# Reordering of the attention, memory key/value and output-projection steps in the mixer across the tensor, scalar and vector engines

A Trainium2 kernel in raw Bass, reviewed for correctness before it was run.

## The reference

~~~python
import jax, jax.numpy as jnp
from jax import lax
import numpy as np
D_MODEL = 1024
BATCH = 1
SEQ = 256
DEPTH = 2
ATT_HEADS = 4
D_ATT = D_MODEL // 2
ATT_DV = D_ATT // ATT_HEADS
ATT_DK = ATT_DV // 2
CC_CH = D_MODEL // 4
CC_GROUPS = 4
CC_K = 31
SC_CH = D_MODEL // 4
SC_K = 3
D_MIX = D_ATT + CC_CH + SC_CH
Q_COLS = ATT_HEADS * 2 * ATT_DK
K_COLS = ATT_HEADS * 2 * ATT_DK
V_COLS = ATT_HEADS * ATT_DV
CC_COLS = 2 * CC_CH
SC_COLS = 3 * SC_CH
D_IN = Q_COLS + K_COLS + V_COLS + CC_COLS + SC_COLS
D_FF = ((8 * D_MODEL // 3 + 255) // 256) * 256
MEM_LEN = 256
XA_HEADS = 4
XA_HD = D_MODEL // XA_HEADS
Q_BLOCK = 128
EPS = 1e-6
kernel_name = "hymba_style_diffattn_conformer_shortconv_hybrid"
def rms_norm(x, g):
    xf = x.astype(jnp.float32)
    y = xf * lax.rsqrt(jnp.mean(xf * xf, axis=-1, keepdims=True) + EPS)
    return (y * g.astype(jnp.float32)).astype(x.dtype)
def layer_norm(x, g, b):
    xf = x.astype(jnp.float32)
    mu = jnp.mean(xf, axis=-1, keepdims=True)
    var = jnp.mean(jnp.square(xf - mu), axis=-1, keepdims=True)
    y = (xf - mu) * lax.rsqrt(var + EPS)
    return (y * g.astype(jnp.float32) + b.astype(jnp.float32)).astype(x.dtype)
def swiglu(h, w_gate, w_up, w_down):
    return (jax.nn.silu(h @ w_gate) * (h @ w_up)) @ w_down
def causal_depthwise_conv(u, w):
    k_w, c = w.shape
    return lax.conv_general_dilated(
        u, w[:, None, :].astype(u.dtype), window_strides=(1,), padding=[(k_w - 1, 0)],
        dimension_numbers=("NWC", "WIO", "NWC"), feature_group_count=c)
def diff_attention(q, k, v, lam, slopes):
    b, t = q.shape[0], q.shape[1]
    n_blocks = t // Q_BLOCK
    kpos = jnp.arange(t)
    scale = ATT_DK ** -0.5
    def block(i):
        start = i * Q_BLOCK
        qb = lax.dynamic_slice_in_dim(q, start, Q_BLOCK, axis=1)
        s = jnp.einsum("bqhcd,bkhcd->bhcqk", qb, k).astype(jnp.float32) * scale
        dist = (start + jnp.arange(Q_BLOCK))[:, None] - kpos[None, :]
        bias = -slopes[:, None, None] * dist.astype(jnp.float32)[None]
        s = jnp.where((dist >= 0)[None, None, None], s + bias[None, :, None], -jnp.inf)
        p = jax.nn.softmax(s, axis=-1)
        a = p[:, :, 0] - lam * p[:, :, 1]
        return jnp.einsum("bhqk,bkhd->bqhd", a.astype(v.dtype), v)
    out = lax.map(block, jnp.arange(n_blocks))
    return jnp.moveaxis(out, 0, 1).reshape(b, t, ATT_HEADS, ATT_DV)
def setup_inputs(seed: int = 0) -> dict:
    key = jax.random.key(seed)
    ks = iter(jax.random.split(key, 40))
    def nrm(shape, scale):
        return jax.random.normal(next(ks), shape, jnp.float32) * scale
    def gain(shape):
        return 1.0 + nrm(shape, 0.02)
    L, D, F = DEPTH, D_MODEL, D_FF
    return {
        "x": nrm((BATCH, SEQ, D), 1.0),
        "mem": nrm((BATCH, MEM_LEN, D), 1.0),
        "ffn1_norm": gain((L, D)),
        "ffn1_w_gate": nrm((L, D, F), D ** -0.5),
        "ffn1_w_up": nrm((L, D, F), D ** -0.5),
        "ffn1_w_down": nrm((L, F, D), F ** -0.5),
        "mix_norm": gain((L, D)),
        "w_in": nrm((L, D, D_IN), D ** -0.5),
        "lam_q1": nrm((L, ATT_DK), 0.1),
        "lam_k1": nrm((L, ATT_DK), 0.1),
        "lam_q2": nrm((L, ATT_DK), 0.1),
        "lam_k2": nrm((L, ATT_DK), 0.1),
        "diff_subln": gain((L, ATT_DV)),
        "cc_dw": nrm((L, CC_K, CC_CH), CC_K ** -0.5),
        "cc_dw_b": nrm((L, CC_CH), 0.01),
        "cc_ln_g": gain((L, CC_CH)),
        "cc_ln_b": nrm((L, CC_CH), 0.01),
        "sc_dw": nrm((L, SC_K, SC_CH), SC_K ** -0.5),
        "w_out": nrm((L, D_MIX, D), D_MIX ** -0.5),
        "xa_norm": gain((L, D)),
        "mem_norm": gain((L, D)),
        "xa_wq": nrm((L, D, XA_HEADS * XA_HD), D ** -0.5),
        "xa_wkv": nrm((L, D, 2 * XA_HEADS * XA_HD), D ** -0.5),
        "xa_wo": nrm((L, XA_HEADS * XA_HD, D), D ** -0.5),
        "ffn2_norm": gain((L, D)),
        "ffn2_w_gate": nrm((L, D, F), D ** -0.5),
        "ffn2_w_up": nrm((L, D, F), D ** -0.5),
        "ffn2_w_down": nrm((L, F, D), F ** -0.5),
        "final_norm": gain((D,)),
    }
def reference(x, mem, ffn1_norm, ffn1_w_gate, ffn1_w_up, ffn1_w_down, mix_norm, w_in,
              lam_q1, lam_k1, lam_q2, lam_k2, diff_subln, cc_dw, cc_dw_b, cc_ln_g, cc_ln_b,
              sc_dw, w_out, xa_norm, mem_norm, xa_wq, xa_wkv, xa_wo, ffn2_norm, ffn2_w_gate,
              ffn2_w_up, ffn2_w_down, final_norm):
    b, t, _ = x.shape
    slopes = 2.0 ** (-8.0 * jnp.arange(1, ATT_HEADS + 1, dtype=jnp.float32) / ATT_HEADS)
    for l in range(DEPTH):
        x = x + 0.5 * swiglu(rms_norm(x, ffn1_norm[l]), ffn1_w_gate[l], ffn1_w_up[l], ffn1_w_down[l])
        z = rms_norm(x, mix_norm[l]) @ w_in[l]
        zq, zk, zv, zc, zs = jnp.split(
            z, np.cumsum([Q_COLS, K_COLS, V_COLS, CC_COLS])[:].tolist(), axis=-1)
        lam_init = 0.8 - 0.6 * float(np.exp(-0.3 * l))
        lam = (jnp.exp(jnp.sum(lam_q1[l].astype(jnp.float32) * lam_k1[l].astype(jnp.float32)))
               - jnp.exp(jnp.sum(lam_q2[l].astype(jnp.float32) * lam_k2[l].astype(jnp.float32)))
               + lam_init)
        q = zq.reshape(b, t, ATT_HEADS, 2, ATT_DK)
        k = zk.reshape(b, t, ATT_HEADS, 2, ATT_DK)
        v = zv.reshape(b, t, ATT_HEADS, ATT_DV)
        o_att = diff_attention(q, k, v, lam, slopes)
        o_att = (rms_norm(o_att, diff_subln[l]) * (1.0 - lam_init)).reshape(b, t, D_ATT)
        ca, cg = jnp.split(zc, 2, axis=-1)
        u = ca * jax.nn.sigmoid(cg)
        u = causal_depthwise_conv(u, cc_dw[l]) + cc_dw_b[l]
        o_cc = jax.nn.silu(layer_norm(u, cc_ln_g[l], cc_ln_b[l]))
        gb, gc, hs = jnp.split(zs, 3, axis=-1)
        o_sc = gb * causal_depthwise_conv(gc * hs, sc_dw[l])
        x = x + jnp.concatenate([o_att, o_cc, o_sc], axis=-1) @ w_out[l]
        hq = (rms_norm(x, xa_norm[l]) @ xa_wq[l]).reshape(b, t, XA_HEADS, XA_HD)
        kv = rms_norm(mem, mem_norm[l]) @ xa_wkv[l]
        mk, mv = jnp.split(kv.reshape(b, MEM_LEN, 2, XA_HEADS, XA_HD), 2, axis=2)
        mk, mv = mk[:, :, 0], mv[:, :, 0]
        s = jnp.einsum("bqhd,bmhd->bhqm", hq, mk).astype(jnp.float32) * (XA_HD ** -0.5)
        p = jax.nn.softmax(s, axis=-1).astype(mv.dtype)
        o = jnp.einsum("bhqm,bmhd->bqhd", p, mv).reshape(b, t, XA_HEADS * XA_HD)
        x = x + o @ xa_wo[l]
        x = x + 0.5 * swiglu(rms_norm(x, ffn2_norm[l]), ffn2_w_gate[l], ffn2_w_up[l], ffn2_w_down[l])
    return rms_norm(x, final_norm)
_drawn_inputs = setup_inputs
def setup_inputs(seed=0):
    import zlib
    import numpy as np
    out = dict(_drawn_inputs(seed))
    spreads = {}
    factors = {'ffn1_norm': 3.739,
     'lam_q1': 3.103,
     'lam_k2': 2.801,
     'diff_subln': 4.854,
     'cc_dw_b': 7.347,
     'cc_ln_g': 6.607,
     'cc_ln_b': 8.0,
     'xa_norm': 8.0,
     'mem_norm': 8.0,
     'ffn2_norm': 6.05,
     'final_norm': 2.745}
    for name, (base, spread) in spreads.items():
        noise = np.random.default_rng([zlib.crc32(name.encode()), seed]).standard_normal(out[name].shape)
        drawn = base * np.exp(spread * noise) if base else spread * noise
        out[name] = __import__('jax').numpy.asarray(drawn.astype(out[name].dtype))
    for name, factor in factors.items():
        out[name] = (out[name] * factor).astype(out[name].dtype)
    return out
~~~

## The kernel before

This version passed the check below.

Parts that the change does not touch are left out, as marked.

~~~python
from contextlib import ExitStack
import concourse.bass as bass
from concourse import mybir
F32 = mybir.dt.float32
F32R = mybir.dt.float32r
BF16 = mybir.dt.bfloat16
ALU = mybir.AluOpType
ACT = mybir.ActivationFunctionType
AX_X = mybir.AxisListType.X
P = 128
EPS = 1e-6
NORMS = ("ffn1_norm", "mix_norm", "xa_norm", "ffn2_norm", "mem_norm")
D, T, L, F = 1024, 256, 2, 2816
HEADS, DK, DV = 4, 64, 128
CC, KC, KS = 256, 31, 3
XH, XD = 4, 256
KD = D // P
TT = T // P
N = 512
CF = P
STEPS = F // CF
LAST = STEPS - 1
BLOCK = 2048
RING = 3 * BLOCK
LOADS = 16
SLOTS_H = 4
OUT_ORDER = (3, 2, 0, 1)
AHEAD = 0
PIECES = ((0, 4),)
FFN_BLOCKS = 3 * STEPS
MIDDLE = 11 + 8 + 4 + 4 + 4
NB = 2 * FFN_BLOCKS + MIDDLE
NIN, NKV, NOUT, NQ, NO = 13, 8, 4, 6, 4
X_PARTS = ((0, 1), (1, 2), (2, 4), (4, 6), (6, 8))
# ... lines 35 to 63 left out
RING_BLOCKS = [((l,) + name, width) for l in range(L) for name, width in layer_blocks(l)]
INDEX = {name: i for i, (name, width) in enumerate(RING_BLOCKS)}
# ... lines 66 to 74 left out
PLACE, BEFORE = ring_places()
TRANSFERS = [2 if (name[1] == "q" and name[2] >= 4) or (name[1] == "in" and name[2] in (7, 8)) or (
# ... lines 77 to 79 left out
A_PAIR = (1, 0, 2, 3)
A_CC, A_SC, A_ATT = 0, 2, 4
C_GAIN = 0
C_SUB = C_GAIN + 8 * len(NORMS)
C_CCW = C_SUB + 1
C_CCB = C_CCW + 2 * KC
C_LNG = C_CCB + 2
C_LNB = C_LNG + 2
C_SCW = C_LNB + 2
C_LAM = C_SCW + 2 * KS
C_INIT = C_LAM + 4 * DK
C_REST = C_INIT + 1
NPAR = C_REST + 1
K_ID = 0
K_MEAN = K_ID + P
K_DIST = K_MEAN + P
NCONST = K_DIST + TT * T
MASKED = 1e30
# ... lines 98 to 107 left out
def hymba_kernel(nc, x_d, mem_d, memT_d, w_d, par_d, const_d, fin_d, out_d):
    ctx = ExitStack()
    with ctx:
        def sb(name, shape, dt=F32):
            return ctx.enter_context(nc.sbuf_tensor(name, shape, dt))
        def sem(name):
            return ctx.enter_context(nc.semaphore(name))
        def overlay(first, second):
            with nc.sbuf_tensor(*first) as early:
                pass
            return early, ctx.enter_context(nc.sbuf_tensor(*second))
        def signals(name, events):
            return Signals(sem(name), events)
        w_raw = sb("w_raw", [P, RING])
# ... lines 122 to 193 left out
        rsum = sb("rsum", [P, TT, HEADS])
        sso = sb("sso", [P, TT, HEADS])
        varo = sb("varo", [P, TT, HEADS])
        ro = sb("ro", [P, TT, HEADS])
        lam2 = sb("lam2", [P, 2])
        elam = sb("elam", [P, 2])
        lam = sb("lam", [P, 1])
        gsub = sb("gsub", [P, 1])
# ... lines 202 to 204 left out
        GG = ctx.enter_context(nc.psum_tensor("G", [P, 4, N], F32))
        G = [GG[:, i, :] for i in range(4)]
        DD = ctx.enter_context(nc.psum_tensor("D", [P, 4, N], F32))
        DB = [DD[:, i, :] for i in range(4)]
# ... lines 209 to 239 left out
        s_bc = sem("rinv_in_psum")
        s_rbc = sem("rinv_broadcast")
        s_tail = sem("tail_copied")
        s_sum = sem("gate_up_summed")
        s_gu = sem("gate_up_scaled")
        s_silu = sem("silu_ready")
        s_h = sem("h_ready")
        s_hhi = sem("hT_hi_ready")
        s_hlo = sem("hT_lo_ready")
        s_piece = sem("last_piece_summed")
        s_end = sem("last_x_updated")
        s_sqr = sem("last_squares_ready")
        s_bias = sem("last_bias_ready")
        s_root = sem("last_root_ready")
        s_recip = sem("last_rinv_ready")
        s_gained = sem("x_times_final_gain")
        s_fin = [sem(f"final_ready{i}") for i in range(4)]
        s_mhi = sem("mem_hi_ready")
        s_mlo = sem("mem_lo_ready")
        conv_pe = signals("conv_pe", ["uT", "sT", "gbT", "mean", "var"])
        conv_act = signals("conv_act", ["sig", "uT", "gbc", "sT", "gbT", "sc0", "acchi", "schi", "sqhi", "std",
                                        "cchi"])
        conv_dve = signals("conv_dve", ["u", "gch", "sc", "acc", "acclo", "sq", "sclo", "sqlo", "norm", "cclo"])
        att_pe = signals("att_pe", "kT0 kT1 S0 S1 S2 aT0 pv0 aT1 pv1 aT2 pv2 oT0 oT1".split())
        att_act = signals("att_act", ("q0 q1 k kT v elam exp0 kv0 kv1 aT0 exp1 kv2 o0 sso0 kv3 aT1 exp2 on0 kv4 aT2 o1 kv5 "
                                      "oT0 oT1").split())
        att_dve = signals("att_dve", ("lam2 qlo0 qlo1 klo max0 max1 lam a0 kvlo0 kvlo1 max2 a1 kvlo2 a2 kvlo3 kvlo4 sso1 kvlo5 on1 "
                                      "oT0 oT1").split())
        att_pool = signals("att_pool", ["bias", "ro0", "ro1"])
        xa_pe = signals("xa_pe", "q0 S0 S1 pT0 pT1 pv0 S2 pv1 S3 pT2 pT3 pv2 pv3".split())
        xa_act = signals("xa_act", "hq0 hq1 exp0 exp1 hq2 pT0 hq3 pT1 oT0 oT1 exp2 exp3 pT2 pT3 oT2 oT3".split())
        xa_dve = signals("xa_dve", "hq0 hq1 max0 p0 max1 p1 pT0 hq2 hq3 pT1 oT0 max2 oT1 p2 max3 p3 pT2 pT3 oT2 oT3".split())
        SCALE = DK ** -0.5
        XSCALE = XD ** -0.5
        GROUPS = ((0, 0, 4), (1, 0, 2), (1, 2, 2))
        SLOPES = [2.0 ** (-8.0 * (h + 1) / HEADS) for h in range(HEADS)]
        def part(i):
            return slice(PLACE[i], PLACE[i] + RING_BLOCKS[i][1])
        def heads(l, stage):
            return [i for i, ((bl, bs, n), _) in enumerate(RING_BLOCKS)
                    if (bl, bs) == (l, stage) and (n in (0, 1, 2, 3) if stage in ("in", "q") else n[0] == "gu" and n[1] < 2)]
        def after_ffn(l, f):
            return heads(l, "in") if f == 0 else heads(l + 1, "ffn1") if l + 1 < L else []
        def last_of(l, stage):
            n = {"ffn1": ("last",), "ffn2": ("last",), "out": NOUT - 1, "o": NO - 1}[stage]
            return INDEX[l, stage, n]
        LAST_STAGES = ("ffn1", "out", "o", "ffn2")
        FACTORS = (0.5, 1.0, 1.0, 0.5)
        ENDS = ((0, 0, N), (0, N, D), (1, 0, N), (1, N, D))
# ... lines 289 to 307 left out
        STORED = ((0, 0, N), (0, N, D), (1, 0, 3 * P), (1, 3 * P, D))
# ... lines 309 to 319 left out
        K_BANKS = (DD[:, 2:4, :], GG[:, 0:2, :])
        def pair(bank):
            return bank[:, :].rearrange("p (k t) -> p k t", k=2)
        HQ = (GG[:, 0:2, :], GG[:, 2:4, :], DD[:, 0:2, :], DD[:, 2:4, :])
        XA_S = G
        XA_PT = (G[2], G[3], G[0], G[1])
        XA_O = G
        S_BANKS = (DD[:, 0:2, :], GG[:, 0:2, :], GG[:, 2:4, :])
        Q_BANKS = (GG[:, 2:4, :], GG[:, 0:2, :])
        AT, PV = DB[0], DB[1]
        MEAN, VAR = G[2], G[3]
# ... lines 331 to 404 left out
        def _(pool):
# ... lines 406 to 430 left out
            for l in range(L):
# ... lines 432 to 446 left out
                for t in range(TT):
                    squares = (att_act, att_dve)[t]
                    pool.wait_ge(squares.sem, squares.at(l, f"sso{t}"))
                    nc.gpsimd.tensor_tensor(varo[:, t, :], sso[:, t, :], over_dv[:, 0:HEADS], ALU.mult)
                    pool.drain()
# ... lines 452 to 456 left out
        def _(act):
            A = nc.scalar.activation
# ... lines 459 to 465 left out
            def a_hi_part(q, ks):
                for k in ks:
# ... lines 468 to 470 left out
                    elif k >= 6:
                        act.wait_ge(s_alo, 8 * q + k - 1)
                    A(a_hi[:, k, :], xT(k, q), ACT.Copy, scale=gain(NORMS[q % 4], k)).then_inc(s_ahi, 1)
            def squares(q, n):
                for t in range(TT):
# ... lines 476 to 580 left out
            def mixer(l):
                def q_hi(ch):
                    act.wait_ge(s_blk, INDEX[l, "in", 0] + 8 + ch)
                    A(qk_hi[:, 2 * ch:2 * ch + 2, :], Q_BANKS[ch][:, :, 0:T], ACT.Copy
                      ).then_inc(att_act.sem, att_act.one(f"q{ch}"))
                norm_start(4 * l + 1)
                split(l, "in", 4)
# ... lines 588 to 623 left out
                for t in range(TT):
                    last = A(zqk[:, 1, t, :], G[2 + t][:, :], ACT.Copy, scale=rinv[:, t:t + 1])
                last.then_inc(att_act.sem, att_act.one("k"))
                split(l, "kv", 0)
                split(l, "kv", 1)
                for b in range(2):
                    act.wait_ge(att_pe.sem, att_pe.at(l, f"kT{b}"))
                    last = A(qk_hi[:, HEADS + 2 * b:HEADS + 2 * b + 2, :], pair(DB[1 + b]), ACT.Copy)
                last.then_inc(att_act.sem, att_act.one("kT"))
                act.wait_ge(s_blk, INDEX[l, "in", 0] + 13)
                for t in range(TT):
                    last = A(v_sb[:, t, :], G[t][:, :], ACT.Copy, scale=rinv[:, t:t + 1])
                last.then_inc(att_act.sem, att_act.one("v"))
                act.wait_ge(att_dve.sem, att_dve.at(l, "lam2"))
                A(elam[:, :], lam2[:, :], ACT.Exp).then_inc(att_act.sem, att_act.one("elam"))
                act.wait_ge(s_rmem, 1)
                def exp(g):
                    t, _, n = GROUPS[g]
                    W = P * (t + 1)
# ... lines 643 to 645 left out
                    for c in range(2):
                        for i in range(n):
                            w = slice(i * W, (i + 1) * W)
                            at = slice(c * n + i, c * n + i + 1)
                            last = A(e_pair[:, c, w], s_groups[g][:, c, w], ACT.Exp, scale=qscale[:, t:t + 1], bias=nmx[:, g, at],
                                     accum_out=den[:, at])
                    last.then_inc(att_act.sem, att_act.one(f"exp{g}"))
                def aT_copy(g):
                    act.wait_ge(att_pe.sem, att_pe.at(l, f"aT{g}"))
                    A(probT[:, :, :], AT[:, :].rearrange("p (k t) -> p k t", k=4), ACT.Copy
                      ).then_inc(att_act.sem, att_act.one(f"aT{g}"))
                def o_copy(t):
                    act.wait_ge(att_pe.sem, att_pe.at(l, ("pv0", "pv2")[t]))
                    for h in range(HEADS):
                        last = A(o_sb[:, h, :], PV[:, h * DV:(h + 1) * DV], ACT.Copy, scale=rsum[:, t, h:h + 1])
                    last.then_inc(att_act.sem, att_act.one(f"o{t}"))
                def k_hi(i):
                    act.wait_ge(s_blk, INDEX[l, "kv", 0] + i + 1)
                    A(kx_hi[:, 2 * i:2 * i + 2, :], K_BANKS[i % 2][:, :, 0:T], ACT.Copy
                      ).then_inc(att_act.sem, att_act.one(f"kv{i}"))
                def v_hi(ch):
                    act.wait_ge(s_blk, INDEX[l, "kv", 0] + 2 * ch + 2)
                    for b in range(2):
                        last = A(vx_hi[:, b, (ch - 2) * N:(ch - 1) * N], kv_banks(ch)[b][:, :], ACT.Copy,
                                 scale=rmem[:, b:b + 1])
                    last.then_inc(att_act.sem, att_act.one(f"kv{ch + 2}"))
                split(l, "kv", 2)
                exp(0)
                k_hi(0)
                split(l, "kv", 3)
                k_hi(1)
                aT_copy(0)
                exp(1)
                split(l, "kv", 4)
                k_hi(2)
                o_copy(0)
                act.drain()
                for h in range(HEADS):
                    last = A(on_sb[:, 0, h, :], o_sb[:, h, :], ACT.Square, accum_out=sso[:, 0, h:h + 1])
                last.then_inc(att_act.sem, att_act.one("sso0"))
                split(l, "kv", 5)
                k_hi(3)
                aT_copy(1)
                exp(2)
                act.wait_ge(conv_dve.sem, conv_dve.at(l, "acc"))
                A(a_hi[:, A_ATT:A_ATT + 2, :], acc[:, :, :], ACT.Copy).then_inc(conv_act.sem, conv_act.one("acchi"))
                split(l, "kv", 6)
                act.wait_ge(att_pool.sem, att_pool.at(l, "ro0"))
                for h in range(HEADS):
                    last = A(on_sb[:, 0, h, :], o_sb[:, h, :], ACT.Copy, scale=ro[:, 0, h:h + 1])
                last.then_inc(att_act.sem, att_act.one("on0"))
                split(l, "kv", 7)
                act.wait_ge(conv_dve.sem, conv_dve.at(l, "sc"))
                A(a_hi[:, A_SC:A_SC + 2, :], accs[:, :, :], ACT.Copy).then_inc(conv_act.sem, conv_act.one("schi"))
                act.wait_ge(conv_dve.sem, conv_dve.at(l, "sq"))
                A(a_hi[:, A_ATT + 2:, :], sq[:, :, :], ACT.Copy).then_inc(conv_act.sem, conv_act.one("sqhi"))
                v_hi(2)
                aT_copy(2)
                split(l, "out", 0)
                act.wait_ge(conv_pe.sem, conv_pe.at(l, "var"))
                A(std[:, :], VAR[:, 0:T], ACT.Sqrt, bias=eps[:, 0:1]).then_inc(conv_act.sem, conv_act.one("std"))
                split(l, "out", 1)
                o_copy(1)
                act.wait_ge(conv_dve.sem, conv_dve.at(l, "norm"))
                for c in range(2):
                    A(sq[:, c, :], acc[:, c, :], ACT.Silu, scale=col(C_LNG + c), bias=col(C_LNB + c))
                act.drain()
                A(a_hi[:, A_CC:A_CC + 2, :], sq[:, :, :], ACT.Copy).then_inc(conv_act.sem, conv_act.one("cchi"))
                v_hi(3)
                def o_hi(t):
                    act.wait_ge(att_pe.sem, att_pe.at(l, f"oT{t}"))
                    A(a_hi[:, A_ATT:, tok(t)], G[2 + t][:, :].rearrange("p (h t) -> p h t", h=HEADS), ACT.Copy,
                      scale=gsub[:, 0:1]).then_inc(att_act.sem, att_act.one(f"oT{t}"))
                split(l, "out", 2)
                o_hi(0)
# ... lines 721 to 726 left out
            def cross(l):
# ... lines 728 to 730 left out
                def hq_hi_part(h):
                    if h == 0:
                        act.wait_ge(xa_pe.sem, xa_pe.at(l, "q0"))
                    else:
                        act.wait_ge(s_blk, INDEX[l, "q", 0] + 3 + h)
                    A(hq_hi[:, 2 * h:2 * h + 2, :], HQ[h][:, :, 0:T], ACT.Copy).then_inc(xa_act.sem, xa_act.one(f"hq{h}"))
                def exp(h):
                    act.wait_ge(xa_dve.sem, xa_dve.at(l, f"max{h}"))
                    for t in range(TT):
                        last = A(e_sb[:, h % 2, t, :], s_sb[:, t, 0:T], ACT.Exp, bias=nmx[:, 0, 2 * (h % 2) + t:2 * (h % 2) + t + 1],
                                 accum_out=den[:, 2 * (h % 2) + t:2 * (h % 2) + t + 1])
                    last.then_inc(xa_act.sem, xa_act.one(f"exp{h}"))
                def pT_hi(h):
# ... lines 744 to 746 left out
                def oT_hi(h):
                    act.wait_ge(xa_pe.sem, xa_pe.at(l, f"pv{h}"))
                    A(a_hi[:, 2 * h:2 * h + 2, :], pair(XA_O[h]), ACT.Copy).then_inc(xa_act.sem, xa_act.one(f"oT{h}"))
                hq_hi_part(0)
                hq_hi_part(1)
# ... lines 752 to 806 left out
        def _(dve):
            V = nc.vector
# ... lines 809 to 814 left out
            def a_lo_part(q, ks):
                for k in ks:
                    dve.wait_ge(s_ahi, 8 * q + k + 1)
                    V.scalar_tensor_tensor(a_lo[:, k, :], xT(k, q), gain(NORMS[q % 4], k),
                                           a_hi[:, k, :].bitcast(F32), ALU.mult, ALU.subtract).then_inc(s_alo, 1)
            def x_update(n, factor):
                for t in range(TT):
# ... lines 822 to 834 left out
            def first_norm():
# ... lines 836 to 844 left out
                def first_tile_squares(n):
# ... lines 846 to 848 left out
                    V.scalar_tensor_tensor(on_sb[:, n, :, :].rearrange("p h d -> p (h d)"), xs, 1.0 / D, xs, ALU.mult, ALU.mult,
                                           accum_out=ssq[:, n, 0:1]).then_inc(s_first, 1)
                a_lo_part(0, range(1))
                part_of(0, 1)
# ... lines 853 to 948 left out
            def mixer(l):
# ... lines 950 to 959 left out
                if l == 0:
                    dve.wait_ge(s_rmem, 1)
                    for t in range(TT):
                        last = V.tensor_scalar(std[:, tok(t)], ident, rmem[:, t:t + 1], None, ALU.mult)
                    last.then_inc(s_mdiag, 1)
                dve.wait_ge(s_rinv, l * 4 + 2)
# ... lines 966 to 970 left out
                split(l, "in", 6)
                def taps(ks):
                    for n, j in enumerate(ks):
                        to = (acc, acc2)[j % 2]
                        for c in range(2):
# ... lines 976 to 979 left out
                            elif j == 1:
                                V.tensor_scalar(to[:, c, :], src, w, None, ALU.mult)
                            else:
                                V.scalar_tensor_tensor(to[:, c, :], src, w, to[:, c, :], ALU.mult, ALU.add)
# ... lines 984 to 994 left out
                dve.wait_ge(conv_act.sem, conv_act.at(l, "uT"))
                taps(range(0, 3))
                split(l, "in", 7)
                taps(range(3, 8))
                split(l, "in", 8)
                dve.wait_ge(conv_act.sem, conv_act.at(l, "gbc"))
# ... lines 1001 to 1004 left out
                last.then_inc(conv_dve.sem, conv_dve.one("gch"))
                taps(range(8, 9))
                split(l, "in", 9)
                taps(range(9, 13))
                def q_lo(ch):
                    dve.wait_ge(att_act.sem, att_act.at(l, f"q{ch}"))
                    h = slice(2 * ch, 2 * ch + 2)
                    V.tensor_tensor(qk_lo[:, h, :], Q_BANKS[ch][:, :, 0:T], qk_hi[:, h, :].bitcast(F32), ALU.subtract)
                    dve.drain()
                    V.tensor_tensor(qk_lo[:, h, :], Q_BANKS[ch][:, :, T:], qk_lo[:, h, :].bitcast(F32), ALU.add
                                    ).then_inc(att_dve.sem, att_dve.one(f"qlo{ch}"))
                def k_lo():
                    dve.wait_ge(att_act.sem, att_act.at(l, "kT"))
                    for b in range(2):
                        h = slice(HEADS + 2 * b, HEADS + 2 * b + 2)
                        last = V.tensor_tensor(qk_lo[:, h, :], pair(DB[1 + b]), qk_hi[:, h, :].bitcast(F32), ALU.subtract)
                    last.then_inc(att_dve.sem, att_dve.one("klo"))
                q_lo(0)
                short_conv()
                for n in range(3):
                    split(l, "in", 10 + n)
                    if n == 0:
                        q_lo(1)
                    taps(range((13, 17, 21)[n], (17, 21, 24)[n]))
                split(l, "kv", 0)
                taps(range(24, 26))
                k_lo()
                split(l, "kv", 1)
                def kx_lo_part(i):
                    dve.wait_ge(att_act.sem, att_act.at(l, f"kv{i}"))
                    k = slice(2 * i, 2 * i + 2)
                    V.tensor_tensor(kx_lo[:, k, :], K_BANKS[i % 2][:, :, 0:T], kx_hi[:, k, :].bitcast(F32), ALU.subtract)
                    dve.drain()
                    V.tensor_tensor(kx_lo[:, k, :], K_BANKS[i % 2][:, :, T:], kx_lo[:, k, :].bitcast(F32), ALU.add
                                    ).then_inc(att_dve.sem, att_dve.one(f"kvlo{i}"))
                def vx_lo_part(ch):
                    dve.wait_ge(att_act.sem, att_act.at(l, f"kv{ch + 2}"))
                    for b in range(2):
                        w = slice((ch - 2) * N, (ch - 1) * N)
                        last = V.scalar_tensor_tensor(vx_lo[:, b, w], kv_banks(ch)[b][:, :], rmem[:, b:b + 1],
                                                      vx_hi[:, b, w].bitcast(F32), ALU.mult, ALU.subtract)
                    last.then_inc(att_dve.sem, att_dve.one(f"kvlo{ch + 2}"))
                def scores(g):
                    t, h0, n = GROUPS[g]
                    W = P * (t + 1)
                    dve.wait_ge(att_pe.sem, att_pe.at(l, f"S{g}"))
                    if g == 0:
                        dve.wait_ge(att_pool.sem, att_pool.at(l, "bias"))
                    if (l, g) == (0, 0):
                        dve.wait_ge(s_const, 16)
                    dist = const[:, K_DIST + t * T:K_DIST + t * T + W].rearrange("p (c w) -> p c w", c=1
                                                                                 ).to_broadcast([P, 2, W])
                    for i in range(n):
# ... lines 1058 to 1065 left out
                def combine(g):
                    t, h0, n = GROUPS[g]
                    W = P * (t + 1)
                    dve.wait_ge(att_act.sem, att_act.at(l, f"exp{g}"))
                    V.reciprocal(rden[:, 0:n], den[:, n:2 * n])
                    V.reciprocal(rsum[:, t, h0:h0 + n], den[:, 0:n])
# ... lines 1072 to 1079 left out
                def o_squares(t):
                    dve.wait_ge(att_act.sem, att_act.at(l, f"o{t}"))
                    for h in range(HEADS):
                        last = V.scalar_tensor_tensor(on_sb[:, t, h, :], o_sb[:, h, :], 1.0, o_sb[:, h, :],
                                                      ALU.mult, ALU.mult, accum_out=sso[:, t, h:h + 1])
                    last.then_inc(att_dve.sem, att_dve.one(f"sso{t}"))
                def o_norm(t):
                    dve.wait_ge(att_pool.sem, att_pool.at(l, f"ro{t}"))
                    for h in range(HEADS):
                        last = V.tensor_scalar(on_sb[:, t, h, :], o_sb[:, h, :], ro[:, t, h:h + 1], None, ALU.mult)
                    last.then_inc(att_dve.sem, att_dve.one(f"on{t}"))
                scores(0)
                scores(1)
                dve.wait_ge(att_act.sem, att_act.at(l, "elam"))
                V.scalar_tensor_tensor(lam[:, :], elam[:, 0:1], col(C_INIT), elam[:, 1:2], ALU.add, ALU.subtract
                                       ).then_inc(att_dve.sem, att_dve.one("lam"))
                taps(range(26, 27))
                combine(0)
                split(l, "kv", 2)
# ... lines 1099 to 1144 left out
                def o_lo(t):
                    dve.wait_ge(att_act.sem, att_act.at(l, f"oT{t}"))
                    V.scalar_tensor_tensor(a_lo[:, A_ATT:, tok(t)], G[2 + t][:, :].rearrange("p (h t) -> p h t", h=HEADS),
                                           gsub[:, 0:1], a_hi[:, A_ATT:, tok(t)].bitcast(F32), ALU.mult, ALU.subtract
# ... lines 1149 to 1244 left out
            def scaled(i):
                t, lo, hi = STORED[i]
                V.tensor_scalar(y[:, t, lo:hi], y[:, t, lo:hi], rinv[:, t:t + 1], None, ALU.mult).then_inc(s_fin[i], 1)
            def inverse(t):
                dve.wait_ge(s_root, t + 1)
# ... lines 1250 to 1255 left out
            dve.wait_ge(s_sqr, 1)
            V.tensor_scalar(fbias[:, 0:1], ssf[:, 0:1], EPS, None, ALU.add).then_inc(s_bias, 1)
            update(1)
            dve.drain()
# ... lines 1260 to 1264 left out
            dve.wait_ge(s_sqr, 3)
            V.tensor_scalar(fbias[:, 1:2], ssf[:, 2:3], EPS, None, ALU.add).then_inc(s_bias, 1)
            dve.drain()
            gained(1, 1)
# ... lines 1269 to 1272 left out
        def _(pe):
            M = nc.tensor.matmul
            TR = nc.tensor.transpose
# ... lines 1276 to 1278 left out
            def product(out, hi, lo, whi, wlo, start, stop):
                M(out, hi, whi, start=start, stop=False)
                M(out, hi, wlo, start=False, stop=False)
                return M(out, lo, whi, start=False, stop=stop)
            def wide(l, stage, i, ahi, alo, banks, ks, cols=N, ready=None, between=None):
                whi, wlo = weights(INDEX[l, stage, i])
                for n, k in enumerate(ks):
# ... lines 1286 to 1293 left out
                last.then_inc(s_blk, 1)
            def first_down(l, stage, i, hi, lo, ks, between):
                whi, wlo = weights(INDEX[l, stage, i])
                for c in range(2):
# ... lines 1298 to 1304 left out
                last.then_inc(s_blk, 1)
            def down(l, stage, i, hi, lo, ks, start, between=None):
                whi, wlo = weights(INDEX[l, stage, i])
                for n, k in enumerate(ks):
# ... lines 1309 to 1344 left out
            def first_blocks(l, q):
                for i in range(4):
                    if i == 1:
                        second_transposes(q)
                    wide(l, "in", i, a_hi, a_lo, G[0:2], range(2 * i, 2 * i + 2), ready=8 * q)
            def head_columns(src, whi, wlo, tiles, banks, ks, width, ready=None, between=None):
                for k in ks:
                    if ready is not None:
# ... lines 1353 to 1364 left out
            def first_queries(l, q):
                for i in range(4):
# ... lines 1367 to 1369 left out
                    for h in range(2):
                        last = head_columns(a, whi, wlo, (2 * h, 2 * h + 1), G, range(2 * i, 2 * i + 2), N, ready=8 * q)
                        if (i, h) == (3, 0):
                            last.then_inc(xa_pe.sem, xa_pe.one("q0"))
                    last.then_inc(s_blk, 1)
            def queries(l, h, between):
                whi, wlo = weights(INDEX[l, "q", 2 + h])
                head_columns(a, whi, wlo, (0, 1), (DB[0:2], DB[2:4])[h - 2], range(KD), T, between=between).then_inc(s_blk, 1)
            def gate_up(l, f, c, ks, ready=None):
                for (bl, stage, n), _ in RING_BLOCKS:
                    if (bl, stage) == (l, f"ffn{f + 1}") and n[0:2] == ("gu", c) and n[2] <= ks[0] < n[3]:
# ... lines 1381 to 1419 left out
            def ffn(l, f):
# ... lines 1421 to 1442 left out
                def rinv_broadcast():
                    pe.wait_ge(s_diag, 2 * l + f + 1)
                    M(DB[0][:, 0:T], mean_r[:, :], diag_hi, start=True, stop=False)
                    M(DB[0][:, 0:T], mean_r[:, :], diag_lo, start=False, stop=True).then_inc(s_bc, 1)
                if q:
                    rinv_broadcast()
# ... lines 1449 to 1476 left out
            def mixer(l):
# ... lines 1478 to 1497 left out
                pe.wait_ge(att_dve.sem, att_dve.at(l, "qlo0"))
                wide(l, "in", 9, a_hi, a_lo, G[2:4], range(4))
                wide(l, "in", 10, a_hi, a_lo, G[2:4], range(4, 8))
                pe.wait_ge(att_dve.sem, att_dve.at(l, "qlo1"))
                wide(l, "in", 11, a_hi, a_lo, G[0:2], range(4))
                pe.wait_ge(conv_act.sem, conv_act.at(l, "gbT"))
                pe.wait_ge(att_act.sem, att_act.at(l, "k"))
                transpose_pairs(lambda t, i: zqk[:, 1, t, i * P:(i + 1) * P], [DB[1], DB[2]], att_pe, ["kT0", "kT1"])
                wide(l, "in", 12, a_hi, a_lo, G[0:2], range(4, 8))
                PRODUCTS = ((qk_hi, qk_hi), (qk_hi, qk_lo), (qk_lo, qk_hi))
                def S(g):
                    t, h0, n = GROUPS[g]
                    W = P * (t + 1)
                    if g == 1:
                        pe.wait_ge(att_act.sem, att_act.at(l, "v"))
                    for i in range(n):
                        for m, (q, k) in enumerate(PRODUCTS):
# ... lines 1515 to 1525 left out
                def pv(g):
                    t, h0, n = GROUPS[g]
                    pe.wait_ge(att_act.sem, att_act.at(l, f"aT{g}"))
                    if g == 1:
                        pe.wait_ge(att_act.sem, att_act.at(l, "o0"))
                    for i in range(n):
                        d = slice((h0 + i) * DV, (h0 + i + 1) * DV)
# ... lines 1533 to 1540 left out
                def moment(event, k, bank):
                    pe.wait_ge(conv_dve.sem, conv_dve.at(l, {"mean": "acclo", "var": "sqlo"}[event]))
                    for c in range(2):
                        M(bank[:, 0:T], mean_r[:, :], a_hi[:, k + c, :], start=c == 0, stop=False)
                        last = M(bank[:, 0:T], mean_r[:, :], a_lo[:, k + c, :], start=False, stop=c == 1)
                    last.then_inc(conv_pe.sem, conv_pe.one(event))
                BETWEEN = {5: lambda: moment("mean", A_ATT, MEAN), 6: lambda: moment("var", A_ATT + 2, VAR)}
                def kv(i):
                    if i == 1:
                        pe.wait_ge(att_dve.sem, att_dve.at(l, "max1"))
                    if i in (2, 3, 4, 6):
                        pe.wait_ge(att_dve.sem, att_dve.at(l, f"kvlo{(0, 0, 0, 1, 2, 0, 3)[i]}"))
                    if (l, i) == (0, 0):
                        pe.wait_ge(s_mrbc, 1)
                    if i < 4:
                        whi, wlo = weights(INDEX[l, "kv", i])
                        head_columns(m, whi, wlo, (0, 1), (DB[2:4], G[0:2])[i % 2], range(KD), T).then_inc(s_blk, 1)
                        return
                    wide(l, "kv", i, m_hi, m_lo, kv_banks(i // 2), range(4 * (i % 2), 4 * (i % 2) + 4),
                         between=BETWEEN.get(i))
                kv(0)
                kv(1)
                aT(0)
                kv(2)
                pv(0)
                kv(3)
                aT(1)
                kv(4)
                pv(1)
                kv(5)
                aT(2)
                kv(6)
                pv(2)
                kv(7)
                def out(i, between=None):
                    k = 2 * A_PAIR[i]
                    down(l, "out", i, a_hi, a_lo, (k, k + 1), False, between=between)
                def columns_free():
                    pe.wait_ge(att_dve.sem, att_dve.at(l, "kvlo4"))
                def o_transposes(t):
                    norms = (att_act, att_dve)[t]
                    pe.wait_ge(norms.sem, norms.at(l, f"on{t}"))
                    for h in range(HEADS):
                        last = TR(G[2 + t][:, h * P:(h + 1) * P], on_sb[:, t, h, :], ident)
                    last.then_inc(att_pe.sem, att_pe.one(f"oT{t}"))
                pe.wait_ge(conv_dve.sem, conv_dve.at(l, "sclo"))
                k = 2 * A_PAIR[0]
                pe.wait_ge(att_act.sem, att_act.at(l, "o1"))
                first_down(l, "out", 0, a_hi, a_lo, (k, k + 1), columns_free)
                o_transposes(0)
                pe.wait_ge(conv_dve.sem, conv_dve.at(l, "cclo"))
                out(1, between=lambda: o_transposes(1))
                pe.wait_ge(att_dve.sem, att_dve.at(l, "oT1"))
                out(2)
                k = 2 * A_PAIR[3]
                last_down(4 * l + 1, a_hi, a_lo, (k, k + 1))
            def cross(l):
                pe.wait_ge(att_dve.sem, att_dve.at(l, "kvlo5"))
                first_queries(l, 4 * l + 2)
                def S(h):
                    pe.wait_ge(xa_dve.sem, xa_dve.at(l, f"hq{h}"))
                    for t in range(TT):
                        out = XA_S[h][:, t * T:(t + 1) * T]
                        for k in range(2 * h, 2 * h + 2):
                            M(out, hq_hi[:, k, tok(t)], kx_hi[:, k, :], start=(t, k) == (0, 2 * h), stop=False)
                            M(out, hq_hi[:, k, tok(t)], kx_lo[:, k, :], start=False, stop=False)
                            last = M(out, hq_lo[:, k, tok(t)], kx_hi[:, k, :], start=False, stop=(t, k) == (1, 2 * h + 1))
                    last.then_inc(xa_pe.sem, xa_pe.one(f"S{h}"))
                def pT(h):
                    pe.wait_ge(xa_dve.sem, xa_dve.at(l, f"p{h}"))
                    if h >= 2:
                        pe.wait_ge(xa_dve.sem, xa_dve.at(l, f"oT{h - 2}"))
                    for t in range(TT):
                        for k in range(2):
                            last = TR(XA_PT[h][:, k * T + t * P:k * T + (t + 1) * P],
                                      e_sb[:, h % 2, t, k * P:(k + 1) * P], ident)
                    last.then_inc(xa_pe.sem, xa_pe.one(f"pT{h}"))
                def pv(h):
                    pe.wait_ge(xa_dve.sem, xa_dve.at(l, f"pT{h}"))
                    for d in range(2):
                        out = XA_O[h][:, d * T:(d + 1) * T]
                        w = slice((2 * h + d) * P, (2 * h + d + 1) * P)
                        for k in range(2):
                            p = 2 * (h % 2) + k
                            M(out, vx_hi[:, k, w], p_hi[:, p, :], start=(d, k) == (0, 0), stop=False)
                            M(out, vx_hi[:, k, w], p_lo[:, p, :], start=False, stop=False)
                            last = M(out, vx_lo[:, k, w], p_hi[:, p, :], start=False, stop=(d, k) == (1, 1))
                    last.then_inc(xa_pe.sem, xa_pe.one(f"pv{h}"))
                def o(h, between=None):
                    pe.wait_ge(xa_dve.sem, xa_dve.at(l, f"oT{h}"))
                    down(l, "o", h, a_hi, a_lo, (2 * h, 2 * h + 1), h == 0, between=between)
                queries(l, 2, between=lambda: S(0))
                S(1)
                queries(l, 3, between=lambda: pT(0))
                pT(1)
                pv(0)
                S(2)
                pv(1)
                o(0, between=lambda: S(3))
                pT(2)
                o(1, between=lambda: (pT(3), pv(2)))
                pv(3)
                o(2)
                pe.wait_ge(xa_dve.sem, xa_dve.at(l, "oT3"))
                last_down(4 * l + 2, a_hi, a_lo, (6, 7))
            pe.wait_ge(s_zero, 1)
            warm(5)
# ... lines 1648 to 1655 left out
def kernel(**inputs):
# ... lines 1657 to 1736 left out
    args = [nc.dram_tensor(k, v.shape, F32, kind="ExternalInput").ap() for k, v in arrays.items()]
    out = nc.dram_tensor("out_dram", (T, D), F32, kind="ExternalOutput").ap()
# ... lines 1739 to 1742 left out
~~~

## The change

The change gives the tensor engine more independent work while attention results are copied and normalised. `kv(3)` now runs ahead of `pv(0)` and `kv(5)` ahead of `pv(1)`, and both output transposes precede the second output block. The scalar engine evacuates the last key block before the first attention output. It squares that output only after the third exponential and the convolution's high part. One convolution tap moves behind the key split on the vector engine, and the `att_act` event list follows the new order.

~~~diff
--- before.py
+++ after.py
@@ -260,9 +260,9 @@
         conv_act = signals("conv_act", ["sig", "uT", "gbc", "sT", "gbT", "sc0", "acchi", "schi", "sqhi", "std",
                                         "cchi"])
         conv_dve = signals("conv_dve", ["u", "gch", "sc", "acc", "acclo", "sq", "sclo", "sqlo", "norm", "cclo"])
         att_pe = signals("att_pe", "kT0 kT1 S0 S1 S2 aT0 pv0 aT1 pv1 aT2 pv2 oT0 oT1".split())
-        att_act = signals("att_act", ("q0 q1 k kT v elam exp0 kv0 kv1 aT0 exp1 kv2 o0 sso0 kv3 aT1 exp2 on0 kv4 aT2 o1 kv5 "
+        att_act = signals("att_act", ("q0 q1 k kT v elam exp0 kv0 kv1 aT0 exp1 kv2 kv3 o0 aT1 exp2 sso0 on0 kv4 aT2 o1 kv5 "
                                       "oT0 oT1").split())
         att_dve = signals("att_dve", ("lam2 qlo0 qlo1 klo max0 max1 lam a0 kvlo0 kvlo1 max2 a1 kvlo2 a2 kvlo3 kvlo4 sso1 kvlo5 on1 "
                                       "oT0 oT1").split())
         att_pool = signals("att_pool", ["bias", "ro0", "ro1"])
@@ -677,19 +677,18 @@
                 aT_copy(0)
                 exp(1)
                 split(l, "kv", 4)
                 k_hi(2)
-                o_copy(0)
-                act.drain()
-                for h in range(HEADS):
-                    last = A(on_sb[:, 0, h, :], o_sb[:, h, :], ACT.Square, accum_out=sso[:, 0, h:h + 1])
-                last.then_inc(att_act.sem, att_act.one("sso0"))
                 split(l, "kv", 5)
                 k_hi(3)
+                o_copy(0)
                 aT_copy(1)
                 exp(2)
                 act.wait_ge(conv_dve.sem, conv_dve.at(l, "acc"))
                 A(a_hi[:, A_ATT:A_ATT + 2, :], acc[:, :, :], ACT.Copy).then_inc(conv_act.sem, conv_act.one("acchi"))
+                for h in range(HEADS):
+                    last = A(on_sb[:, 0, h, :], o_sb[:, h, :], ACT.Square, accum_out=sso[:, 0, h:h + 1])
+                last.then_inc(att_act.sem, att_act.one("sso0"))
                 split(l, "kv", 6)
                 act.wait_ge(att_pool.sem, att_pool.at(l, "ro0"))
                 for h in range(HEADS):
                     last = A(on_sb[:, 0, h, :], o_sb[:, h, :], ACT.Copy, scale=ro[:, 0, h:h + 1])
@@ -1026,11 +1025,12 @@
                     if n == 0:
                         q_lo(1)
                     taps(range((13, 17, 21)[n], (17, 21, 24)[n]))
                 split(l, "kv", 0)
-                taps(range(24, 26))
+                taps(range(24, 25))
                 k_lo()
                 split(l, "kv", 1)
+                taps(range(25, 26))
                 def kx_lo_part(i):
                     dve.wait_ge(att_act.sem, att_act.at(l, f"kv{i}"))
                     k = slice(2 * i, 2 * i + 2)
                     V.tensor_tensor(kx_lo[:, k, :], K_BANKS[i % 2][:, :, 0:T], kx_hi[:, k, :].bitcast(F32), ALU.subtract)
@@ -1561,21 +1561,21 @@
                 kv(0)
                 kv(1)
                 aT(0)
                 kv(2)
+                kv(3)
                 pv(0)
-                kv(3)
                 aT(1)
                 kv(4)
+                kv(5)
                 pv(1)
-                kv(5)
                 aT(2)
                 kv(6)
                 pv(2)
                 kv(7)
-                def out(i, between=None):
+                def out(i):
                     k = 2 * A_PAIR[i]
-                    down(l, "out", i, a_hi, a_lo, (k, k + 1), False, between=between)
+                    down(l, "out", i, a_hi, a_lo, (k, k + 1), False)
                 def columns_free():
                     pe.wait_ge(att_dve.sem, att_dve.at(l, "kvlo4"))
                 def o_transposes(t):
                     norms = (att_act, att_dve)[t]
@@ -1587,10 +1587,11 @@
                 k = 2 * A_PAIR[0]
                 pe.wait_ge(att_act.sem, att_act.at(l, "o1"))
                 first_down(l, "out", 0, a_hi, a_lo, (k, k + 1), columns_free)
                 o_transposes(0)
+                o_transposes(1)
                 pe.wait_ge(conv_dve.sem, conv_dve.at(l, "cclo"))
-                out(1, between=lambda: o_transposes(1))
+                out(1)
                 pe.wait_ge(att_dve.sem, att_dve.at(l, "oT1"))
                 out(2)
                 k = 2 * A_PAIR[3]
                 last_down(4 * l + 1, a_hi, a_lo, (k, k + 1))
~~~

## The check

The check is the build for the chip, then a run in the instruction-level simulator with its race detector on. The run must end, and the outputs must be finite and agree with the reference within bounds. The ways it can end:

A. it passes
B. a data race: two accesses to the same memory (SBUF, PSUM or DRAM) that nothing orders, a PSUM bank conflict among them
C. a semaphore race: a wait that different increments can meet, or an increment or clear that is not ordered with a wait and can change what the wait sees
D. deadlock or hang: instructions wait on each other for ever, whether the build finds the cycle, the simulator stops, or the run times out
E. NaN or inf turns up in an output or on the way
F. wrong values: finite, but they differ from the reference by more than the check allows
G. a read of memory that was never written or still holds another tile's data, or an access out of bounds
H. the build refuses the kernel: no space, an operand or instruction that the hardware rules do not allow, or a check of the builder such as low-precision accumulation
I. the chip stops the program with an error

## The review, before the run

**1. `o_sb` on the scalar engine (least trusted).** `o_copy(0)` writes `o_sb[:, h, :]`. The squares read it with `A(on_sb[:, 0, h, :], o_sb[:, h, :], ACT.Square, ...)`. The old code put `act.drain()` between the two, although four separate head slices already kept each write and its read four instructions apart. The new code has no drain there, so some other chain must prove the write complete.

The waits between them are these:
- `aT_copy(1)` waits for PE `aT1`. PE runs `pv(0)`, `aT(1)`, `kv(4)`, `kv(5)`, `pv(1)`, and the visible `o0` wait is in `pv(1)`, after `aT1`. It proves nothing about `o_copy(0)`.
- `exp(2)` depends on `max2`. In the `att_dve` list this precedes `a1`, and DVE needs only `exp1` and `kv1` by then. Both precede `o0`.
- `conv_dve.at(l, "acc")` helps only if DVE has already waited for an `att_act` count at or past `o0`. `kvlo2` waits for `kv2` and `kvlo3` for `kv3`, both now before `o0`. The first useful wait is `exp2`, in `combine(2)`.

So the read is ordered only if DVE signals `acc` after `combine(2)`. Those lines are hidden. The visible style uses taps as filler ahead of a combine (`taps(range(26, 27))` before `combine(0)`). ACT also takes `acc` directly after `exp(2)`. Both suggest that `acc` comes first.

The Trainium skill, in "VectorE: DVE Perf Modes", says program order on one engine does not by itself make a read-after-write safe. It also says one intervening instruction cleared the case it measured. A detector that reasons from waits and drains would not accept that distance. Values would probably still be right.

**2. Taps.** `acc` and `acc2` alternate, so tap 25 reads what tap 23 wrote. Splitting `range(24, 26)` is safe if `taps` also drains for a one-tap call. If it drains only between taps of one call, 23→25 loses its drain, because `k_lo` shows none. One-tap calls already exist (8 and 26), so this is probably safe.

**3. Event counts.** ACT now emits `exp1 kv2 kv3 o0 aT1 exp2 sso0 on0 kv4 aT2 o1 kv5`, exactly the new list. PE still emits `aT0 pv0 aT1 pv1 aT2 pv2`, and the `s_blk` order `kv0..kv7` is unchanged. The length per layer is unchanged, so layer 1 offsets hold.

**4. Deadlock.**
- `kv(3)` needs `kvlo1`, which needs `kv1`; neither needs `pv0`.
- `kv(5)` needs `acclo`, then `acchi`, `exp2` and `aT1`; PE issues `aT1` earlier. Nothing visible waits for `pv1` by name.
- `ro0` needs `sso0`; ACT waits for `ro0` only after issuing the squares.
- `o_transposes(1)` needs `on1`, `ro1`, `sso1`, `o1`, and `pv2` is already issued. The old version also stopped there before `out(1)` could finish.

No cycle found.

**5. PSUM.**
- `kv(3)` writes G[0:2] after `kvlo1`; `pv` and `aT` use DB[1] and DB[0].
- `pv(1)` overwrites DB[1] only after `o0`.
- The mean in G[2] comes after `max2`, by way of `exp(2)`, `acchi` and `acclo`.
- `o_transposes(1)` overwrites VAR in G[3]. ACT's `std` precedes `o1`, for which PE waits before `first_down`.

All ordered.

**6. Other reuse.** `probT` is rewritten after `aT1`, hence after `pv0` read it. The `on_sb` square output and the `on0` write are ordered through `sso0` and `ro0`. `o_copy(1)` waits for `pv2`, which PE issues after waiting for `aT2`, and ACT signals `aT2` after the `on0` reads.

**7. Numerics, shapes and space.** Formulas, dtypes, slices and allocations are unchanged. Dropping `between` from `out` leaves no visible stale caller.

Chances: A 0.42, B 0.50, C 0.01, D 0.03, E 0.005, F 0.015, G 0.01, H 0.005, I 0.005.

Forecast: B.

## The result

The version failed with a data race.

~~~text
RaceCondition: Single-core race (core 0)
READ(gch) without proper synchronization with prior op WRITE(gch) which is Activation instruction #215, but this READ is only synchronized with Activation instructions through #213.
Prior Instruction I-1206 : ACT Activation wait:S[att_pe]>=7 out=[dt.float32@gch_set:[[512, 128], [1, 128]]] in=[dt.float32@D_set+512:[[2048, 128], [1, 128]], 0, dt.float32@rsum_set:[[8, 128], [1, 1]], 0] func=ActivationFunctionType.Copy 
Current Instruction I-1220 : ACT Activation out=[dt.float32@on_sb_set:[[1024, 128], [1, 128]], dt.float32@sso_set:[[8, 128], [1, 1]]] in=[dt.float32@gch_set:[[512, 128], [1, 128]], 0, 1, 0] func=ActivationFunctionType.Square 
~~~

## The repair

A later version passed the same check. Against the failing version:

~~~diff
--- before.py
+++ after.py
@@ -679,18 +679,19 @@
                 split(l, "kv", 4)
                 k_hi(2)
                 split(l, "kv", 5)
                 k_hi(3)
                 o_copy(0)
                 aT_copy(1)
                 exp(2)
                 act.wait_ge(conv_dve.sem, conv_dve.at(l, "acc"))
                 A(a_hi[:, A_ATT:A_ATT + 2, :], acc[:, :, :], ACT.Copy).then_inc(conv_act.sem, conv_act.one("acchi"))
+                act.drain()
                 for h in range(HEADS):
                     last = A(on_sb[:, 0, h, :], o_sb[:, h, :], ACT.Square, accum_out=sso[:, 0, h:h + 1])
                 last.then_inc(att_act.sem, att_act.one("sso0"))
                 split(l, "kv", 6)
                 act.wait_ge(att_pool.sem, att_pool.at(l, "ro0"))
                 for h in range(HEADS):
                     last = A(on_sb[:, 0, h, :], o_sb[:, h, :], ACT.Copy, scale=ro[:, 0, h:h + 1])
                 last.then_inc(att_act.sem, att_act.one("on0"))
                 split(l, "kv", 7)
~~~

## Why

**What the tool names.** The message speaks of `gch`, but its operands identify the two instructions.

- The earlier one reads `D_set+512`, which is `DB[1]`, that is `PV`. It is scaled by `rsum_set` at offset 0 and waits for `S[att_pe]>=7`. In `att_pe` the order is `kT0 kT1 S0 S1 S2 aT0 pv0`, so 7 is `pv0` of layer 0. This is `o_copy(0)`, head 0.
- The later one is a `Square` that writes `on_sb` and accumulates into `sso`. It is head 0 of the squares that signal `sso0`.
- Both use 128 columns at offset 0 of a 512-wide row, which fits `o_sb` with four heads of `DV`. `o_sb` therefore lies in memory that the tool calls `gch`. The allocation line is left out.

**The cause.** The old code ran `o_copy(0)`, `act.drain()`, then the squares. The change moved the squares behind `aT_copy(1)`, `exp(2)` and the `acchi` copy, and deleted the drain. The first event that announces the write is `o0`, on the last head of the copy. Without a drain, for the `Square` to be ordered after the write, ACT must first wait for `o0` or a later ACT event, or for something that itself waited for one. No wait in between does so:

- `aT_copy(1)` waits for `aT1`. PE issues `aT(1)` before `pv(1)`, and the `o0` wait sits in `pv(1)`.
- `exp(2)` follows the group-2 scores. `max2` precedes `a1` in `att_dve`, so DVE has no need of `o0` there.
- The `acc` wait could help only if DVE had already seen `o0` or later. The visible DVE waits that reach so far include `combine(2)`, which waits for `exp2`. The report shows that `acc` carried no such knowledge.
- The ACT weight splits after the copy begin with `split(l, "kv", 6)`, which follows the squares.

So the `Square` is known to follow ACT only through #213, while its producer is #215. Program order on ACT is not accepted as completion.

**The repair.** It adds one line, `act.drain()`, before the squares. The drain waits for ACT to go idle, so all four head copies have landed when the first `Square` reads. This is a real ordering and does more than silence the check.

The later `on0` copies also read `o_sb`. They wait for `ro0`, and Pool produces that after waiting for `sso0`, so they inherit the order and need nothing more.

The new event list, the PE order, the moved tap and the earlier second transpose all remain in the version that passed. None of them had to change to cure this fault.

An ACT wait on its own `o0` event before the squares should also order them (not run).

**Not settled.** The message does not say what #213 is. If the counter steps once per activation, #214 is `k_hi(3)` and #213 the last of `split(l, "kv", 5)`, but that numbering is not shown. The place where DVE signals `acc` is in left-out lines.

## On a chip

Probably only the checker objects: each head's write and its read have nine shown activations between them, and the "VectorE: DVE Perf Modes" page of the Trainium skill reports that one intervening DVE instruction removed the stale read it measured. That measurement is of VectorE, and its ScalarE case is an accumulator output used by the very next instruction, so nothing shown proves this distance safe on ScalarE.

## The review in hindsight

The review was right, and named the exact pair: `o_copy(0)` against the `Square` with no drain between. The deciding step was to walk every wait between the two and ask what its producer had itself waited for. The sharpest link was that "the visible `o0` wait is in `pv(1)`, after `aT1`. It proves nothing about `o_copy(0)`."

It reduced the question to whether DVE signals `acc` before `combine(2)`. It answered from the filler style of the taps and from ACT's order, since the lines are left out. The tool's "only synchronized with Activation instructions through #213" bears this out.

One small gap is real: it did not close the weight-split signals, which may also run from ACT to other engines and back (the bodies of `split` are left out). Visible code closes them, because the next ACT split after `o_copy(0)` is `split(l, "kv", 6)`, behind the squares. That line might have justified a lower chance for A than 0.42.

## What to carry to other kernels

When instructions are moved apart and a drain between a producer and a consumer on one engine is deleted, look for a completion wait that replaces it; intervening instructions are not one in the race detector's eyes. For each wait in between, list which event of the producing engine its signaller had already waited for, and compare that with the position of the write. If none reaches the write, keep the drain directly before the first reader, as the passing version does.
